# A change to a kernel

A Trainium2 kernel in Tile for eight cores. Each change is traced through the code before it is run; then its result is given, and at the end why.

## The inputs

From the reference program:

~~~python
D_MODEL = 1024
BATCH = 1
SEQ = 512
DEPTH = 2
CHUNK = 64
N_META = 16
EPS = 1e-6
GLA_HEADS = 4
GLA_DK = D_MODEL // 2 // GLA_HEADS
GLA_DV = D_MODEL // GLA_HEADS
GLA_GATE_RANK = 16
GLA_TAU = 16.0
S5_WIDTH = D_MODEL
S5_GROUP = 16
S5_GROUPS = S5_WIDTH // S5_GROUP
S5_STATE = 64
ATT_HEADS = 16
ATT_KV_HEADS = 2
ATT_HEAD_DIM = 64
ATT_GROUP = ATT_HEADS // ATT_KV_HEADS
WINDOW = 128
WINDOW_CHUNKS = WINDOW // CHUNK
BAND = N_META + WINDOW_CHUNKS * CHUNK
REL_BUCKETS = 32
REL_MAX_DIST = 128
N_BRANCH = 3
GLA_QK_W = GLA_HEADS * GLA_DK
GLA_V_W = GLA_HEADS * GLA_DV
ATT_Q_W = ATT_HEADS * ATT_HEAD_DIM
ATT_KV_W = ATT_KV_HEADS * ATT_HEAD_DIM
IN_SIZES = (GLA_QK_W, GLA_QK_W, GLA_V_W, GLA_GATE_RANK, GLA_V_W,
            S5_WIDTH, S5_WIDTH,
            ATT_Q_W, ATT_KV_W, ATT_KV_W, ATT_Q_W,
            N_BRANCH * D_MODEL)
IN_TOTAL = sum(IN_SIZES)
kernel_name = "hybrid_gla_s5_swa_parallel_gated"
~~~

The reference program's inputs, by name, type and shape, before any split over the cores:

~~~text
x: bfloat16 [1, 512, 1024]
meta_tokens: bfloat16 [16, 1024]
rel_bias: bfloat16 [32, 16]
norm_g: bfloat16 [2, 1024]
w_in: bfloat16 [2, 1024, 10512]
gla_w_a2: bfloat16 [2, 16, 512]
gla_b_a: bfloat16 [2, 512]
gla_norm_g: bfloat16 [2, 256]
s5_a_re: bfloat16 [2, 64, 64]
s5_a_im: bfloat16 [2, 64, 64]
s5_b_re: bfloat16 [2, 64, 64, 16]
s5_b_im: bfloat16 [2, 64, 64, 16]
s5_c_re: bfloat16 [2, 64, 16, 64]
s5_c_im: bfloat16 [2, 64, 16, 64]
s5_d: bfloat16 [2, 1024]
s5_log_dt: bfloat16 [2, 64]
s5_w_glu: bfloat16 [2, 1024, 1024]
attn_sinks: bfloat16 [2, 16]
w_gla_out: bfloat16 [2, 1024, 1024]
w_s5_out: bfloat16 [2, 1024, 1024]
w_attn_out: bfloat16 [2, 1024, 1024]
w_out: bfloat16 [2, 1024, 1024]
final_norm_g: bfloat16 [1024]
~~~

## The kernel

This version passes the check below. Parts that the changes do not touch are left out, as marked.

~~~python
import numpy as np
import ml_dtypes
import concourse.bass as bass
from concourse import mybir
F32 = mybir.dt.float32
BF = mybir.dt.bfloat16
HF = mybir.dt.float16
A = mybir.AluOpType
AF = mybir.ActivationFunctionType
AX = mybir.AxisListType
G8 = [list(range(8))]
ALL = ("core_a", "core_b", "hbm")
# ... lines 13 to 22 left out
COL = (0, 1, 3, 4, 2)
HCOL = (slice(0, 3), slice(3, 5))
# ... lines 25 to 72 left out
                tc.tile_pool(name="dr", bufs=1, space=bass.MemoryType.DRAM) as dr:
            build(tc, nc, ins, outs, wp, ap, tp, pc, pf, pt, ps, dr)
def build(tc, nc, ins, outs, wp, ap, tp, pc, pf, pt, ps, dr):
    V, S, P, T = nc.vector, nc.scalar, nc.gpsimd, nc.tensor
    def mm2(name="mm"):
        return pc.tile([128, 2, 512], F32, name=name, tag="pc")
    def mmh(name):
        return pc.tile([128, 2048], BF, name=name, tag="pc")
    def fill(name, dt=F32):
        return pf.tile([128, 512 if dt == F32 else 1024], dt, name=name, tag="fl")
    def bank(name, dt=F32):
# ... lines 84 to 89 left out
    def C(k, rows=128):
        o, n = co[k]
        return cst[0:rows, o:o + n]
# ... lines 93 to 104 left out
    line = ap.tile([128, 272], BF, name="line")
# ... lines 106 to 112 left out
        V.tensor_copy(out=rbx[:], in_=rb[:].unsqueeze(2).to_broadcast([32, 2, 64]))
        lp = sbank("lp")
        T.matmul(lp[:, 0:208], lhsT=rbx[:].rearrange("p h i -> p (h i)"), rhs=C("oh", 32), start=True, stop=True)
        V.tensor_copy(out=line[0:64, 64:272], in_=lp[0:64, 0:208])
        V.tensor_copy(out=line[64:128, 0:208], in_=lp[64:128, 0:208])
# ... lines 118 to 120 left out
    def bias_tiles(ld):
# ... lines 122 to 130 left out
        for hh, o in ((0, 64), (1, 0)):
            rs = slice(64 * hh, 64 * hh + 64)
# ... lines 133 to 135 left out
    identh_ = wp.tile([128, 128], HF, name="identh")
    P.tensor_copy(out=identh_[:], in_=ident)
    identh = identh_[:]
    idf = ap.tile([128, 128], F32, name="idf")
    P.tensor_copy(out=idf[:], in_=ident)
# ... lines 141 to 168 left out
    W = []
# ... lines 170 to 228 left out
    H = [ap.tile([128, 8, 278], HF, name="H0a", tag="Ha"), ap.tile([128, 8, 260], HF, name="H0b", tag="Hb")]
# ... lines 230 to 235 left out
    V.tensor_copy(out=gT[:], in_=gp[:, 0:8])
    for n in (4, 0, 1, 2, 3):
        rows, src = (128, xt[:, n, :]) if n < 4 else (16, xm[:])
        hf, c0 = ((0, 16), (0, 144), (1, 0), (1, 128), (0, 0))[n]
        tb = bank("tb", BF)
        for r in range(8):
            T.transpose(tb[:, r * 128:r * 128 + rows], src[:, r * 128:r * 128 + 128], ident[0:rows, 0:rows])
        V.tensor_tensor(out=H[hf][:, :, c0:c0 + rows], in0=tb[:].rearrange("p (r c) -> p r c", c=128)[:, :, 0:rows],
                        in1=gT[:].unsqueeze(2).to_broadcast([128, 8, rows]), op=A.mult)
        junk = ap.tile([128, 1024], BF, name=f"junk{n}", tag="sq")
        S.activation(out=junk[0:rows], in_=src, func=AF.Square, scale=1.0 / 32, accum_out=ss0[0:rows, COL[n]:COL[n] + 1])
    rt = ap.tile([128, 5], F32, name="rt")
    rB = ap.tile([128, L], F32, name="rB")
    def rstd(half, src):
        P.tensor_tensor(out=rt[:, HCOL[half]], in0=src, in1=neghalf[:, HCOL[half]], op=A.pow)
# ... lines 251 to 256 left out
    def rstd_bcast(half, o, en, hl=None):
# ... lines 258 to 260 left out
        for k in ks:
            rows = 16 if k == 4 else 128
            c = {4: 0, 0: 16, 1: 144, 2: 0, 3: 128}[k]
            T.matmul(rb[:, c:c + rows], lhsT=rh[0:rows, COL[k]:COL[k] + 1].to_broadcast([rows, 128]), rhs=ident[0:rows, 0:rows], start=True, stop=False)
            T.matmul(rb[:, c:c + rows], lhsT=rl[0:rows, COL[k]:COL[k] + 1].to_broadcast([rows, 128]), rhs=ident[0:rows, 0:rows], start=False, stop=True)
        return rb[:, 0:HALF[half][1]]
    h = ap.tile([128, L], F32, name="h")
    def residual():
# ... lines 269 to 272 left out
        S.copy(out=h[:, 16:528], in_=tb[:, 0:512])
        S.copy(out=h[:, 0:16], in_=tb[:, 512:528])
    par = ap.tile([128, 2, 16], F32, name="par")
    trig = ap.tile([128, 2, 16, 66], F32, name="trig")
    sinT, cosT = trig[:, 0], trig[:, 1]
# ... lines 278 to 289 left out
        V.tensor_copy(out=C1[:].rearrange("p g i -> p (g i)"), in_=cb[:, 0:128])
        V.tensor_copy(out=C2[0:64].rearrange("p g i -> p (g i)"), in_=cb[64:128, 0:128])
        V.tensor_copy(out=C2[64:128].rearrange("p g i -> p (g i)"), in_=cb[0:64, 0:128])
# ... lines 293 to 297 left out
        tc.add_manual_dep(a.ins, b.ins.name, mybir.DependencyInfo(mybir.DependencyClass.NoSync, mybir.DependencyReason.DATA), reason="activation table order")
    def angles(l_, en):
        ang = ap.tile([128, 2, 8, 66], F32, name=f"ang{l_}", tag="ang0")
        ktmp = ap.tile([128, 8, 66], F32, name=f"ktmp{l_}", tag=("e2", "scr1")[l_])
        ls = slice(8 * l_, 8 * l_ + 8)
        en.tensor_tensor(out=ang[:, 0], in0=f8_[:, ls].unsqueeze(2).to_broadcast([128, 8, 66]),
                               in1=C("iota").unsqueeze(1).to_broadcast([128, 8, 66]), op=A.mult)
        def rest():
# ... lines 306 to 313 left out
            sin_ = S.activation(out=trig[:, :, ls], in_=ang[:], func=AF.Sin, scale=TWO_PI)
            if l_ == 1:
                follow(sin_, su["after"])
            sh_.append(S.activation(out=cosT[:, ls], in_=cosT[:, ls], func=AF.Square))
# ... lines 318 to 323 left out
        P.tensor_copy(out=praw2[:], in_=praw[:].unsqueeze(2).to_broadcast([16, 2, 2, 64]))
# ... lines 325 to 330 left out
        V.tensor_copy(out=par[:].rearrange("p a b -> p (a b)"), in_=pb[:, 0:32])
# ... lines 332 to 334 left out
    def s5_tables():
# ... lines 336 to 340 left out
        S.activation(out=dt_[:], in_=ldt[:], func=AF.Exp)
        z, th = t16("z"), t16("th")
        V.tensor_tensor(out=z[:], in0=are, in1=dt_[:], op=A.mult)
        V.tensor_tensor(out=th[:], in0=aim, in1=dt_[:], op=A.mult)
        tz, r8 = t16("tz"), t16("r8")
        S.activation(out=tz[:], in_=z[:], func=AF.Tanh, scale=0.5)
        S.activation(out=r8[:], in_=z[:], func=AF.Exp, scale=8.0)
# ... lines 348 to 351 left out
        V.tensor_scalar(out=th[:], in0=th[:], scalar1=1.0 / (2 * np.pi), scalar2=None, op0=A.mult)
# ... lines 353 to 355 left out
        V.tensor_scalar(out=f8[:], in0=f[:], scalar1=8.0, scalar2=None, op0=A.mult)
        reduce_turns(f8[:], f8[:], kk[:])
        sn, sh = t16("sn"), t16("sh")
        S.activation(out=sn[:], in_=f[:], func=AF.Sin, scale=TWO_PI)
        shi_ = S.activation(out=sh[:], in_=f[:], func=AF.Sin, scale=TWO_PI / 2)
# ... lines 361 to 378 left out
        P.tensor_copy(out=dec8[:], in_=r8[:].unsqueeze(2).to_broadcast([128, 16, 66]))
# ... lines 380 to 384 left out
        P.tensor_copy(out=B2[0:64], in_=B1[64:128])
        P.tensor_copy(out=B2[64:128], in_=B1[0:64])
# ... lines 387 to 390 left out
        V.scalar_tensor_tensor(out=cm1[:], in0=sh[:], scalar=-2.0, in1=sh[:], op0=A.mult, op1=A.mult)
        V.tensor_tensor(out=ni[:], in0=mag[:], in1=sn[:], op=A.mult)
        yield
        V.scalar_tensor_tensor(out=nr[:], in0=cm1[:], scalar=1.0, in1=em1[:], op0=A.add, op1=A.mult)
        yield
        V.tensor_tensor(out=nr[:], in0=nr[:], in1=cm1[:], op=A.add)
# ... lines 397 to 399 left out
        P.tensor_tensor(out=cfr[:], in0=nr[:], in1=are, op=A.mult)
        yield
        P.tensor_tensor(out=t1[:], in0=ni[:], in1=aim, op=A.mult)
        yield
        P.tensor_tensor(out=cfr[:], in0=cfr[:], in1=t1[:], op=A.add)
        yield
        P.tensor_tensor(out=cfr[:], in0=cfr[:], in1=den[:], op=A.mult)
        yield
        P.tensor_tensor(out=cfi[:], in0=ni[:], in1=are, op=A.mult)
        yield
        P.tensor_tensor(out=t1[:], in0=nr[:], in1=aim, op=A.mult)
        yield
        P.tensor_tensor(out=cfi[:], in0=cfi[:], in1=t1[:], op=A.subtract)
        yield
        P.tensor_tensor(out=cfi[:], in0=cfi[:], in1=den[:], op=A.mult)
# ... lines 415 to 431 left out
        P.tensor_scalar(out=PR[:, :, 1:2], in0=nr[:].unsqueeze(2), scalar1=1.0, scalar2=None, op0=A.add)
        yield
        P.tensor_copy(out=PI[:, :, 1:2], in_=ni[:].unsqueeze(2))
# ... lines 435 to 445 left out
        P.tensor_scalar(out=pI[:], in0=pI[:], scalar1=nsgn, scalar2=None, op0=A.mult)
        yield
        s5_setup_a0(0)
        P.tensor_scalar(out=al[:], in0=PR[:], scalar1=sgn, scalar2=None, op0=A.mult)
        yield
        P.tensor_scalar(out=be[:], in0=PI[:], scalar1=-1.0, scalar2=None, op0=A.mult)
# ... lines 452 to 457 left out
    def s5_setup_a0(l):
        ls = slice(8 * l, 8 * l + 8)
        ta = ap.tile([128, 8, 16, 9], F32, name="cpa", tag="scr0")
        P.tensor_tensor(out=its(ta), in0=B1[:, l].unsqueeze(3).to_broadcast(shi), in1=pR[:, ls, :].unsqueeze(2).to_broadcast(shi), op=A.mult)
# ... lines 462 to 464 left out
        P.tensor_tensor(out=dm[:], in0=ident[0:16, 0:16].unsqueeze(1).to_broadcast([16, 8, 16]),
                        in1=d16[:, l].unsqueeze(2).to_broadcast([16, 8, 16]), op=A.mult)
        su["dm"] = dm
    def s5_setup_p(l):
        s5_dm(l)
        ls = slice(8 * l, 8 * l + 8)
        C1, C2 = c_parts(l)
        cc = ap.tile([128, 2, 8, 16, 9], F32, name="cc", tag="big0")
        P.tensor_tensor(out=cc[:, 0], in0=C2[:].unsqueeze(3).to_broadcast(sh4), in1=be[:, ls, :].unsqueeze(2).to_broadcast(sh4), op=A.mult)
        P.tensor_tensor(out=cc[:, 1], in0=C1[:].unsqueeze(3).to_broadcast(sh4), in1=al[:, ls, :].unsqueeze(2).to_broadcast(sh4), op=A.mult)
        CP = ap.tile([128, 8, 16, 9], BF, name=f"CP{l}", tag="CP")
        P.tensor_tensor(out=CP[:], in0=cc[:, 0], in1=cc[:, 1], op=A.add)
        su["CP"] = CP
    def s5_setup_w(l, after):
        ta = su[l]
        ls = slice(8 * l, 8 * l + 8)
        tb_ = ap.tile([128, 8, 16, 9], F32, name="cpb", tag="scr1")
        en = V if l == 0 else P
        m_ = en.tensor_tensor(out=its(tb_), in0=B2[:, l].unsqueeze(3).to_broadcast(shi), in1=pI[:, ls, :].unsqueeze(2).to_broadcast(shi), op=A.mult)
        if l == 0:
            follow(m_, after)
        Wn = ap.tile([128, 8, 16, 8], BF, name=f"Wn{l}", tag="Wn")
        en.tensor_tensor(out=Wn[:], in0=its(ta), in1=its(tb_), op=A.add)
        if l == 0:
            su[l] = (Wn, su["CP"])
        su["Wn"] = Wn
    def s5_setup_e():
        rest, cosine = angles(1, P)
        su["rest"] = rest(), cosine
        for _ in range(4):
            next(su["rest"][0])
        s5_setup_a0(1)
    def s5_setup_f(after):
        su["after"] = after
        next(su["rest"][0])
    def s5_setup_g0():
        s5_setup_w(1, None)
        su["rest"][1]()
    def s5_setup_g():
        l, ls = 1, slice(8, 16)
        C1, C2 = c_parts(1)
        tb2 = ap.tile([128, 8, 16, 9], F32, name="cpc", tag="scr2")
        P.tensor_tensor(out=tb2[:], in0=C2[:].unsqueeze(3).to_broadcast(sh4), in1=be[:, ls, :].unsqueeze(2).to_broadcast(sh4), op=A.mult)
        s5_dm(l)
        ta = ap.tile([128, 8, 16, 9], F32, name="cpd", tag="scr0")
        CP = ap.tile([128, 8, 16, 9], BF, name="CP1", tag="CP")
        m_ = V.tensor_tensor(out=ta[:], in0=C1[:].unsqueeze(3).to_broadcast(sh4), in1=al[:, ls, :].unsqueeze(2).to_broadcast(sh4), op=A.mult)
        su["cp"] = V.tensor_tensor(out=CP[:], in0=ta[:], in1=tb2[:], op=A.add)
        su[l] = (su["Wn"], CP)
    def s5_setup_b(l):
        Wn = su["Wn"]
        wb = mmh("wb")
        for g in range(8):
            T.transpose(wb[:, g * 128:g * 128 + 128], Wn[:, g].rearrange("p i t -> p (i t)"), ident)
        g1 = ap.tile([128, 8, 128], BF, name=f"G1{l}", tag="G1")
        g2 = ap.tile([128, 8, 128], BF, name=f"G2{l}", tag="G2")
        wbv = wb[:, 0:1024].rearrange("p (g n) -> p g n", n=128)
        S.copy(out=g1[:], in_=wbv)
        su["g2"] = V.tensor_copy(out=g2[:, :, 0:64], in_=wbv[:, :, 64:128])
        V.tensor_scalar(out=g2[:, :, 64:128], in0=wbv[:, :, 0:64], scalar1=-1.0, scalar2=None, op0=A.mult)
        G1.append(g1)
        G2.append(g2)
    def s5_setup_c(l):
        Wn, CP = su[l]
        dm = su["dm"]
        kp = mm2("kp")
        for g in range(8):
            T.matmul(kp[0:16, g // 4, (g % 4) * 128:(g % 4) * 128 + 128], lhsT=Wn[:, g, :, 7],
                     rhs=CP[:, g, :, 0:8], start=(g % 4 == 0), stop=False)
            if g % 4 == 3:
                T.matmul(kp[0:16, g // 4].rearrange("p (q s) -> p q s", s=8)[:, :, 0], lhsT=ident[0:16, 0:16],
                         rhs=dm[:, g - 3:g + 1].rearrange("p g i -> p (g i)"), start=False, stop=True)
        Kb = ap.tile([16, 2, 512], BF, name=f"Kb{l}", tag="Kb")
        S.copy(out=Kb[:], in_=kp[0:16])
        q1 = ap.tile([128, 8, 16, 8], BF, name=f"Q1{l}", tag="Wn")
        P.tensor_copy(out=q1[:], in_=CP[:, :, :, 1:9])
        Q1.append(q1)
        qq = ap.tile([128, 8, 16, 8], BF, name=f"Q2{l}", tag="Q2")
        q1_ = V.tensor_copy(out=qq[0:64], in_=CP[64:128, :, :, 1:9])
        q2_ = V.tensor_scalar(out=qq[64:128], in0=CP[0:64, :, :, 1:9], scalar1=-1.0, scalar2=None, op0=A.mult)
        if l == 0:
            follow(q1_, su["scan"])
            follow(q2_, su["scan"])
        Q2.append(qq)
        su[l] = Kb
    def s5_setup_d(l, h_):
        if h_ == 0:
            TT.append(ap.tile([128, 8, 128], BF, name=f"TT{l}", tag="TT"))
        tp_ = (fill if l == 0 else sbank)("ttp")
        for t in range(8):
            T.matmul(tp_[:].rearrange("p (q s) -> p q s", s=8)[:, :, t:8], lhsT=C("band", 16)[:, 7 - t:135 - t],
                     rhs=su[l][:, h_].rearrange("p (q s) -> p q s", s=8)[:, :, 0:8 - t], start=(t == 0), stop=(t == 7))
        S.copy(out=TT[l][:, 4 * h_:4 * h_ + 4].rearrange("p g c -> p (g c)"), in_=tp_[:])
    dSs = [dr.tile([128, 8, 66], BF, name=f"dSs{l_}") for l_ in range(2)]
    dYg = [dr.tile([128, 8, 66], BF, name=f"dYg{l_}") for l_ in range(2)]
    def regroup(t):
# ... lines 561 to 571 stand in the diff
    env.__dict__.update(locals())
    with tc.manual_schedule(engines={mybir.EngineType.PE, mybir.EngineType.Pool, mybir.EngineType.SP}):
        layer(env, 0)
        layer(env, 1)
def layer(e, l):
    tc, nc, ap, tp = e.tc, e.nc, e.ap, e.tp
    V, S, P, T = e.V, e.S, e.P, e.T
    mm2, bank, sbank, fill, C = e.mm2, e.bank, e.sbank, e.fill, e.C
    w, ident, identh, rt, rB = e.W[l], e.ident, e.identh, e.rt, e.rB
    H = e.H if l == 0 else e.Hn
    last = l == 1
    def at(shape, dt, name):
        return ap.tile(shape, dt, name=name, tag=name)
    def half(wt, name, hf, out, rhs=None, M=128, pool=fill, defer=False):
        a, n = HALF[hf]
        p = pool(f"{name}{hf}")
        for r in range(8):
            T.matmul(p[0:M, 0:n], lhsT=wt[:, r, 0:M], rhs=H[hf][:, r, 0:n] if rhs is None else rhs[hf][:, r, 0:n], start=(r == 0), stop=(r == 7))
        if defer:
            return lambda part=3: out(p, hf, slice(a, a + n), n, part)
        out(p, hf, slice(a, a + n), n)
    def open_x(outs, sems, stream):
        G.cm = tc.collective(replica_groups=G8, stream=stream, shared_outs=outs, sems=sems)
        G.cc, G.k = G.cm.__enter__(), 0
    def close_x():
        G.cm.__exit__(None, None, None)
    def gathers(pairs):
        for o, s_ in pairs:
            G.cc.remote_dma_broadcast_einops(o, s_, remote_sem=G.cc.sems[G.k], repeat="R p f -> S p R f")
            G.cc.wait_inc(G.cc.sems[G.k], 16, acquire=[o])
            G.k += 1
    def halves_of(t):
        return [t[:, 0:8 * 272].rearrange("p (r n) -> p r n", r=8), t[:, 8 * 272:8 * 528].rearrange("p (r n) -> p r n", r=8)]
    G = K()
    def branch_x():
        ya = at([128, 8 * 528], BF, "gat0")
        G.yAll = [ya[:, 0:8 * 264].rearrange("p (r n) -> p r n", r=8), ya[:, 8 * 264:].rearrange("p (r n) -> p r n", r=8)]
        G.aAll = halves_of(at([128, 8 * 528], BF, "gat1"))
        G.gAll = halves_of(at([128, 8 * 528], BF, "gat2"))
        G.sAll = halves_of(ap.tile([128, 8 * 528], BF, name="sAll", tag="big0"))
        G.ssA = at([128, 8, 5], F32, "ssA")
        open_x(G.yAll + G.aAll + G.gAll + G.sAll + [G.ssA[:]], 9, "q")
    G.decx = ap.tile([128, 64, 8], F32, name="decx", tag="decx")
    def norm_a(hf):
        if l == 0:
            o = e.ss0[:, HCOL[hf]]
            V.tensor_scalar(out=o, in0=o, scalar1=1e-6, scalar2=None, op0=A.add)
            e.rstd(hf, o)
        else:
            nn = 3 - hf
            sm_ = at([128, 3], F32, f"ssum{hf}")
            d = V.tensor_reduce(out=sm_[:, 0:nn], in_=e.Hs[hf][:].rearrange("p r k -> p k r"), axis=AX.X, op=A.add)
            e.rstd(hf, sm_[:, 0:nn])
            if hf == 1:
                e.chain[:] = [1, d, d]
                e.load_in(1, w, ("gg", "ag", "sg", "m0"))
    def norm_b(hf):
        S.copy(out=rB[:, HALF[hf][0]:HALF[hf][0] + HALF[hf][1]], in_=e.rstd_bcast(hf, rt, V))
    Kd = at([128, L], HF, "Kd")
    def out_x(p, hf, sl, n, part):
        if part & 1:
            V.tensor_tensor(out=e.alr[0:16, sl], in0=p[64:80, 0:n], in1=rB[64:80, sl], op=A.mult)
        if part & 2:
            V.tensor_tensor(out=Kd[0:64, sl], in0=p[0:64, 0:n], in1=rB[0:64, sl], op=A.mult)
    def kd():
        for a, n in HALF:
            P.tensor_copy(out=Kd[64:128, a:a + n], in_=Kd[0:64, a:a + n])
    Ss = at([128, 8, 66], BF, "Ss")
    def out_si(p, hf, sl, n, part):
        V.tensor_tensor(out=Ss[:, :, sl.start // 8:sl.stop // 8], in0=p[:, 0:n].rearrange("p (n t) -> p t n", t=8),
                        in1=rB[:, sl].rearrange("p (n t) -> p t n", t=8), op=A.mult)
    bg = None
    def drip(n):
        for _ in range(n):
            if bg is not None:
                next(bg, None)
    Qbd = e.Qbd
    def out_aq(p, hf, sl, n):
        o = 16 if hf == 0 else 0
        for hh in range(2):
            rs = slice(64 * hh, 64 * hh + 64)
            V.scalar_tensor_tensor(out=Qbd[rs, 4 * hf:4 * hf + 4, rs], in0=p[rs, o:o + 256].rearrange("p (c i) -> p c i", i=64), scalar=0.125,
                                   in1=rB[rs, sl.start + o:sl.stop].rearrange("p (c i) -> p c i", i=64), op0=A.mult, op1=A.mult)
            if hf == 0:
                V.scalar_tensor_tensor(out=Qbd[rs, 8, rs], in0=p[rs, 0:64], scalar=0.125, in1=rB[rs, 0:64], op0=A.mult, op1=A.mult)
    U = at([128, 8, 66], BF, "U")
    def s5_up():
        q = nc.sync if l == 0 else nc.gpsimd
        q.dma_start(out=e.dSs[l][:], in_=Ss[:])
        ud = q.dma_start(out=U[:], in_=e.regroup(e.dSs[l]))
        if not last:
            e.load_late()
        if last:
            e.chain[:] = [1, ud, ud]
            e.load_in(1, w, ("m1", "m2"))
            e.load_out(1, w)
    la = at([128, 5, 128], BF, "la")
    dec = at([128, 9], F32, "dec")
    ktM = at([16, 128], HF, "ktM")
    ktM2 = at([16, 128], HF, "ktM2")
    eM2 = at([16, 128], F32, "eM2")
    ee = at([128, 5, 128], F32, "ee")
    def gla_la():
        lb = [sbank("lb0"), sbank("lb1")]
        for n in range(5):
            rows, t0 = (128, 16 + 128 * n) if n < 4 else (16, 0)
            dst = lb[0][:, n * 128:n * 128 + 128] if n < 4 else lb[1][0:16, 0:128]
            T.matmul(dst, lhsT=e.alr[:, t0:t0 + rows], rhs=e.wa2[:, l, :], start=True, stop=True)
        sp_ = S.activation(out=la[:, 0:4].rearrange("p n d -> p (n d)"), in_=lb[0][:], func=AF.Softplus, scale=-1.0)
        if l == 0:
            e.follow(sp_, e.sh_[-1])
        return S.activation(out=la[0:16, 4], in_=lb[1][0:16, 0:128], func=AF.Softplus, scale=-1.0)
    def gla_rp():
        decx = G.decx
        rp = [sbank("rp0"), sbank("rp1")]
        for n in range(5):
            rows = 128 if n < 4 else 16
            dst = rp[0][:, n * 128:n * 128 + 128] if n < 4 else rp[1][0:16, 0:128]
            T.matmul(dst, lhsT=C("rev")[0:rows, 0:rows], rhs=la[0:rows, n, :], start=True, stop=True)
        T.matmul(rp[1][0:16, 256:384], lhsT=C("rev")[0:16, 0:16], rhs=la[0:16, 4, :], start=True, stop=False)
        T.matmul(rp[1][0:16, 256:384], lhsT=C("ind")[:, 0:1].to_broadcast([128, 16]), rhs=la[:, 0, :], start=False, stop=True)
        for n in range(4):
            T.matmul(rp[1][:, 128 + 2 * n:130 + 2 * n], lhsT=la[:, n, :], rhs=C("ind"), start=True, stop=True)
        S.activation(out=ee[0:16, 4], in_=rp[1][0:16, 0:128], func=AF.Exp, scale=-1.0 / 16)
        S.activation(out=eM2[:], in_=rp[1][0:16, 256:384], func=AF.Exp, scale=-1.0 / 16)
        S.activation(out=ee[:, 0:4].rearrange("p n d -> p (n d)"), in_=rp[0][:], func=AF.Exp, scale=-1.0 / 16)
        S.activation(out=dec[:, 1:8], in_=rp[1][:, 129:136], func=AF.Exp, scale=-1.0 / 16)
        S.activation(out=decx[:, :, 1:8], in_=dec[:, 1:8].unsqueeze(1).to_broadcast([128, 64, 7]), func=AF.Copy)
    cosT = e.cosT[:, 8 * l:8 * l + 8, :].rearrange("p (a g) n -> p a (g n)", a=2)
    sinT = e.sinT[:, 8 * l:8 * l + 8, :].rearrange("p (a g) n -> p a (g n)", a=2)
    zc = at([128, 8, 66], BF, "zc")
    zs = at([128, 8, 66], BF, "zs")
    def s5_scan():
        D1 = mm2("D1")
        for g in range(8):
            T.matmul(D1[:, g // 4, (g % 4) * 66:(g % 4) * 66 + 66], lhsT=e.G1[l][:, g], rhs=U[:, g], start=True, stop=True)
        e1 = at([128, 2, 264], F32, "e1")
        e2 = at([128, 2, 264], F32, "e2")
        V.tensor_tensor(out=e1[:], in0=D1[:, :, 0:264], in1=cosT, op=A.mult)
        for a, pl in ((0, fill), (1, fill)):
            D2 = pl(f"D2{a}")
            for g in range(4):
                T.matmul(D2[:, g * 66:g * 66 + 66], lhsT=e.G2[l][:, 4 * a + g], rhs=U[:, 4 * a + g], start=True, stop=True)
            V.tensor_tensor(out=e2[:, a], in0=D2[:, 0:264], in1=sinT[:, a], op=A.mult)
        V.tensor_tensor(out=e1[:], in0=e1[:], in1=e2[:], op=A.add)
        ys = at([128, 2, 264], F32, "ys")
# ... lines 718 to 724 stand in the diff
    def tok(n):
        rows, hf, c0 = (128, n // 2, (16, 144, 0, 128)[n]) if n < 4 else (16, 0, 0)
        pk = bank("pk")
        for r in range(8):
            T.matmul(pk[0:rows, 0:320], lhsT=H[hf][:, r, c0:c0 + rows], rhs=w.tok[:, r, :], start=(r == 0), stop=(r == 7))
        sc = rt[0:rows, COL[n]:COL[n] + 1]
        S.activation(out=vs[0:rows, n], in_=pk[0:rows, 128:256], func=AF.Copy, scale=sc)
        S.activation(out=Va[0:rows, n], in_=pk[0:rows, 256:320].unsqueeze(1).to_broadcast([rows, 2, 64]), func=AF.Copy, scale=sc)
# ... lines 733 to 740 stand in the diff
        else:
            V.scalar_tensor_tensor(out=ktM[:], in0=pk[0:16, 0:128], scalar=sc, in1=ee[0:16, 4], op0=A.mult, op1=A.mult)
            V.scalar_tensor_tensor(out=ktM2[:], in0=pk[0:16, 0:128], scalar=sc, in1=eM2[:], op0=A.mult, op1=A.mult)
    Yg = at([128, 8, 66], BF, "Yg")
    yS = at([128, L], BF, "yS")
    exps = []
    def s5_y():
        Y = mm2("Y")
        for g in range(8):
            a, o = g // 4, (g % 4) * 66
            T.matmul(Y[:, a, o:o + 66], lhsT=e.TT[l][:, g], rhs=U[:, g], start=True, stop=False)
            T.matmul(Y[:, a, o + 1:o + 66], lhsT=e.Q1[l][:, g].rearrange("p i s -> p (i s)"), rhs=zc[:, g, 0:65], start=False, stop=False)
            T.matmul(Y[:, a, o + 1:o + 66], lhsT=e.Q2[l][:, g].rearrange("p i s -> p (i s)"), rhs=zs[:, g, 0:65], start=False, stop=True)
        e.marks[0] = gel = S.activation(out=Yg[:].rearrange("p (a g) n -> p a (g n)", a=2), in_=Y[:, :, 0:264], func=AF.Gelu_apprx_tanh)
        if exps:
            tc.add_manual_dep(gel.ins, exps[-1].ins.name, mybir.DependencyInfo(mybir.DependencyClass.NoSync, mybir.DependencyReason.DATA), reason="keep the exponential table")
        nc.sync.dma_start(out=e.regroup(e.dYg[l]), in_=Yg[:])
    def s5_yp():
        yAll = G.yAll
        dv = e.dYg[l][:]
        for a in range(2):
            nc.sync.dma_start(out=yS[:, 264 * a:264 * a + 264], in_=bass.AP(dv.tensor, dv.offset + 264 * a, [[528, 128], [1, 264]]))
        return [(yAll[a], yS[:, 264 * a:264 * a + 264]) for a in range(2)]
    mx = at([128, 9], F32, "mx")
    nm = at([128, 9], F32, "nm")
    sm = at([128, 9], F32, "sm")
    es = at([128, 9], F32, "es")
    rd = at([128, 9], F32, "rd")
    Pn = at([128, 9, 144], HF, "Pn")
    sk = e.sink[:, l:l + 1]
    def att_p(b):
        if b == 0:
            G.Pf = ap.tile([128, 9, 144], F32, name="Pf", tag="scr2")
        Pf = G.Pf
        sp = mm2("sp")[:, 0] if b == 1 else fill("sp")
        for j in range(3):
            c = 3 * b + j
            o = j * 144
            bt = e.bias["m" if c == 8 else ("0" if c == 0 else ("1" if c == 1 else ("o" if c % 2 else "e")))]
            q = Qbd[:, c, :]
            if c == 8:
                ks = [(0, 0, 16)]
            elif c == 0:
                ks = [(0, 0, 80)]
            elif c == 1:
                ks = [(0, 0, 144)]
            elif c % 2:
                ks = [(0, 0, 16), (16, 16 + 64 * (c - 1), 128)]
            else:
                ks = [(0, 0, 16), (16, 16 + 64 * c, 64), (80, 16 + 64 * (c - 1), 64)]
            T.matmul(sp[:, o:o + 144], lhsT=ident, rhs=bt[:], start=True, stop=False)
            for i, (d, s0, n) in enumerate(ks):
                T.matmul(sp[:, o + d:o + d + n], lhsT=q, rhs=Kd[:, s0:s0 + n], start=False, stop=(i == len(ks) - 1))
        bs = slice(3 * b, 3 * b + 3)
        V.tensor_reduce(out=mx[:, bs], in_=sp[:, 0:432].rearrange("p (c k) -> p c k", k=144), axis=AX.X, op=A.max)
        V.tensor_scalar(out=nm[:, bs], in0=mx[:, bs], scalar1=sk, scalar2=-1.0, op0=A.max, op1=A.mult)
        for j in range(3):
            c = 3 * b + j
            S.activation(out=Pf[:, c], in_=sp[:, j * 144:j * 144 + 144], func=AF.Exp, bias=nm[:, c:c + 1], accum_out=sm[:, c:c + 1])
        exps.append(S.activation(out=es[:, bs], in_=nm[:, bs], func=AF.Exp, bias=sk))
        V.tensor_tensor(out=rd[:, bs], in0=sm[:, bs], in1=es[:, bs], op=A.add)
        V.reciprocal(out=rd[:, bs], in_=rd[:, bs])
        P.tensor_tensor(out=Pn[:, bs], in0=Pf[:, bs], in1=rd[:, bs].unsqueeze(2).to_broadcast([128, 3, 144]), op=A.mult)
    sil = {}
    def silu2(name, hf, after=None, defer=False):
        if name not in sil:
            sil[name] = at([128, L], HF, "s_" + name)
        s = sil[name]
        def out(p, hf, sl, n):
            x = tp.tile([128, 272], F32, name="gx")
            th = tp.tile([128, 272], F32, name="th")
            m_ = V.tensor_tensor(out=x[:, 0:n], in0=p[:, 0:n], in1=rB[:, sl], op=A.mult)
            if after is not None:
                e.follow(m_, after)
            S.activation(out=th[:, 0:n], in_=x[:, 0:n], func=AF.Tanh, scale=0.5)
            fin_ = lambda: V.scalar_tensor_tensor(out=s[:, sl], in0=th[:, 0:n], scalar=1.0, in1=x[:, 0:n], op0=A.add, op1=A.mult)
            if not defer:
                fin_()
            box.append(fin_)
        box = []
        half(getattr(w, name), "p_" + name, hf, out)
        return box[0]
    qT = at([128, L], HF, "qT")
    def out_gq(p, hf, sl, n):
        V.scalar_tensor_tensor(out=qT[:, sl], in0=p[:, 0:n], scalar=float(128 ** -0.5), in1=rB[:, sl], op0=A.mult, op1=A.mult)
    st0 = at([128, 128], BF, "st0")
    def gla_d0():
        G.st = ap.tile([128, 128, 8], BF, name="st", tag="st")
        d0 = sbank("d0")
        T.matmul(d0[:, 0:128], lhsT=ktM[:], rhs=vs[0:16, 4], start=True, stop=True)
        S.copy(out=st0[:], in_=d0[:, 0:128])
    def gla_dp(a):
        dp = bank(f"dp{a}")
# ... lines 834 to 840 stand in the diff
                             data1=dp[:], initial=0.0, op0=A.mult, op1=A.add)
    PT = at([128, 8, 128], HF, "PT")
    PTm = at([16, 9, 128], HF, "PTm")
    ga = at([128, L], BF, "g_att")
    def att_t():
        b1, b2 = sbank("b1", HF), sbank("b2", HF)
        for c in range(8):
            T.transpose(b1[:, c * 128:c * 128 + 128], Pn[:, c, 16:144], identh)
        S.copy(out=PT[:].rearrange("p c q -> p (c q)"), in_=b1[:])
        for c in range(8):
            T.transpose(b2[0:16, c * 128:c * 128 + 128], Pn[:, c, 0:16], identh)
        V.tensor_copy(out=PTm[:, 0:8].rearrange("p c q -> p (c q)"), in_=b2[0:16, :])
    def att_t2():
        b3 = sbank("b3", HF)
        T.transpose(b3[0:16, 0:128], Pn[:, 8, 0:16], identh)
        V.tensor_copy(out=PTm[:, 8], in_=b3[0:16, 0:128])
    def att_o(k, hook=None):
        sa = sil["ag"]
        aAll = G.aAll
        Vm = Va[0:16, 4].rearrange("p a d -> p (a d)")
        for a in range(2):
            O = bank(f"O{a}")
            T.matmul(O[:], lhsT=Vm, rhs=PTm[:, 4 * a:4 * a + 4].rearrange("p c q -> p (c q)"), start=True, stop=False)
            for c in range(4 * a, 4 * a + 4):
                vt = (Va if c % 2 else Vb)[:, c // 2].rearrange("p a d -> p (a d)")
                dst = O[:, (c % 4) * 128:(c % 4) * 128 + 128]
                T.matmul(dst, lhsT=vt, rhs=PT[:, c], start=False, stop=(c % 4 == 3))
            Ov = O[:].rearrange("p (c q) -> p c q", q=128)
            t0 = 16 + 256 * a
            for hh in range(2):
                rs = slice(64 * hh, 64 * hh + 64)
                m_ = V.scalar_tensor_tensor(out=ga[rs, t0:t0 + 256].rearrange("p (c i) -> p c i", i=64), in0=Ov[rs, :, rs], scalar=0.5,
                                       in1=sa[rs, t0:t0 + 256].rearrange("p (c i) -> p c i", i=64), op0=A.mult, op1=A.mult)
                if 2 * a + hh >= k:
                    e.follow(m_, e.marks[1])
            if a == 0 and hook is not None:
                hook()
        om = sbank("om")
        T.matmul(om[:, 0:128], lhsT=Vm, rhs=PTm[:, 8], start=True, stop=True)
        for hh in range(2):
            rs = slice(64 * hh, 64 * hh + 64)
            m_ = V.scalar_tensor_tensor(out=ga[rs, 0:16], in0=om[rs, 64 * hh:64 * hh + 16], scalar=0.5, in1=sa[rs, 0:16], op0=A.mult, op1=A.mult)
            if k < 9:
                e.follow(m_, e.marks[1])
        return [(aAll[i], ga[:, a:a + n]) for i, (a, n) in enumerate(HALF)]
    gs = at([128, L], BF, "g_s5")
    def s5_glu():
        ssg = sil["sg"]
        yAll = G.yAll
        yo = ap.tile([128, 2, 264], F32, name="yo", tag="ys")
        sAll = G.sAll
        p = mm2("p_glu")
        for hf in range(2):
            for r in range(8):
                T.matmul(p[:, hf, 0:264], lhsT=w.glu[:, r, :], rhs=yAll[hf][:, r, :], start=(r == 0), stop=(r == 7))
        for hf in range(2):
            tg = tp.tile([128, 272], F32, name="th")
            S.activation(out=tg[:, 0:264], in_=p[:, hf, 0:264], func=AF.Tanh, scale=0.5)
            m_ = V.scalar_tensor_tensor(out=yo[:, hf], in0=tg[:, 0:264], scalar=1.0, in1=yS[:, 264 * hf:264 * hf + 264], op0=A.add, op1=A.mult)
        yov = yo[:].rearrange("p a (t n) -> p (a t) n", n=66)
        for a, n in HALF:
            V.scalar_tensor_tensor(out=gs[:, a:a + n].rearrange("p (n t) -> p t n", t=8), in0=yov[:, :, a // 8:(a + n) // 8], scalar=0.25,
                                   in1=ssg[:, a:a + n].rearrange("p (n t) -> p t n", t=8), op0=A.mult, op1=A.mult)
        gathers([(sAll[i], gs[:, a:a + n]) for i, (a, n) in enumerate(HALF)])
    gg = at([128, L], BF, "g_gla")
    og = at([128, L], F32, "og")
    rg = at([128, 5], F32, "rg")
    ssm = at([128, 5], F32, "ssm")
    def gla_o(hf):
        sgate = sil["gg"]
        a0, n0 = HALF[hf]
        sq = at([128, 272], BF, f"sq{hf}")
        o = bank(f"o{hf}")
        for c in (range(5) if hf == 0 else range(5, 9)):
            t0, n = (0, 16) if c == 0 else (16 + 64 * (c - 1), 64)
            T.matmul(o[:, t0 - a0:t0 - a0 + n], lhsT=(st0[:] if c == 0 else G.st[:, :, c - 1]), rhs=qT[:, t0:t0 + n], start=True, stop=True)
        e.marks[3] = S.activation(out=sq[:, 0:n0], in_=o[:, 0:n0], func=AF.Square)
        V.scalar_tensor_tensor(out=og[:, a0:a0 + n0], in0=o[:, 0:n0], scalar=0.5, in1=sgate[:, a0:a0 + n0], op0=A.mult, op1=A.mult)
        return sq
    def gla_ss(sqs):
        sst = sbank("sst")
        for k in range(5):
            c, hf, c0 = COL[k], (0, 0, 1, 1, 0)[k], (16, 144, 0, 128, 0)[k]
            T.matmul(sst[:, c:c + 1], lhsT=sqs[hf][:, c0:c0 + 128], rhs=C("ones")[:, 0:1], start=True, stop=True)
        V.tensor_scalar(out=ssm[:], in0=sst[:, 0:5], scalar1=128e-6, scalar2=None, op0=A.add)
# ... lines 926 to 930 left out
        V.tensor_tensor(out=ssw[:], in0=ssA[:], in1=e.pair[:].unsqueeze(2).to_broadcast([128, 8, 5]), op=A.mult)
        e.marks[1] = V.tensor_reduce(out=rg[:], in_=ssw[:].rearrange("p r k -> p k r"), axis=AX.X, op=A.add)
        P.tensor_tensor(out=rg[:], in0=rg[:], in1=e.neghalf[:, 0:5], op=A.pow)
    def gla_h():
        G.hl = e.rstd_split(slice(0, 5), rg, V)
# ... lines 936 to 942 left out
    tm = [at([128, L], HF, f"tm{j}") for j in range(3)]
    def gate(j, hf, pool=fill):
        def out(p, hf, sl, n):
            x = tp.tile([128, 272], F32, name="gx")
            V.tensor_tensor(out=x[:, 0:n], in0=p[:, 0:n], in1=rB[:, sl], op=A.mult)
            S.activation(out=tm[j][:, sl], in_=x[:, 0:n], func=AF.Tanh, scale=0.5)
# ... lines 949 to 969 left out
    def tail(htok):
# ... lines 971 to 983 left out
        hf_ = ap.tile([128, 512], F32, name="hf", tag="ys")
        rtf = at([128, 4], F32, "rtf")
        with tc.collective(replica_groups=G8, stream="y", shared_outs=mAll + fAll + sAl, sems=9) as cc:
            def send(k, dst, src):
                cc.remote_dma_broadcast_einops(dst, src, remote_sem=cc.sems[k], repeat="R p f -> S p R f")
# ... lines 989 to 996 left out
            for hf in range(2):
                sl = slice(16 + 256 * hf, 272 + 256 * hf)
# ... lines 999 to 1004 left out
                for k, (n0, nn) in enumerate(pieces):
                    if n0 // 2 != hf:
                        continue
                    c = slice(16 + 128 * n0, 16 + 128 * (n0 + nn))
# ... lines 1009 to 1013 left out
            def head(k):
# ... lines 1015 to 1019 left out
                c = slice(128 * n0, 128 * (n0 + nn))
                V.scalar_tensor_tensor(out=hf_[:, c], in0=fb[:, 0:128 * nn], scalar=0.5, in1=htok[:].rearrange("p n c -> p (n c)")[:, c], op0=A.mult, op1=A.add)
                for n in range(n0, n0 + nn):
                    jk = tp.tile([128, 128], F32, name="jk", tag="th")
                    S.activation(out=jk[:], in_=hf_[:, 128 * n:128 * n + 128], func=AF.Square, scale=1.0 / 32, accum_out=ssf[:, n:n + 1])
            def message(k):
                n0, nn = pieces[k]
                c = slice(128 * n0, 128 * (n0 + nn))
# ... lines 1028 to 1121 left out
    if l == 0:
# ... lines 1123 to 1152 left out
        P.tensor_copy(out=e.gown[:], in_=e.gownb[:])
        P.tensor_scalar(out=e.ghalf[:], in0=e.gownb[:], scalar1=0.5, scalar2=None, op0=A.mult)
        branch_x()
        py = s5_yp()
# ... lines 1157 to 1178 left out
        hg = ap.tile([128, L], F32, name="hg", tag="ys")
        P.tensor_scalar(out=hg[:], in0=e.h[:], scalar1=e.gown[:], scalar2=None, op0=A.mult)
# ... lines 1181 to 1187 left out
    else:
# ... lines 1189 to 1209 left out
        py = s5_yp()
# ... lines 1211 to 1234 left out
        S.copy(out=htok[:].rearrange("p n c -> p (n c)"), in_=hb[:])
# ... lines 1236 to 1239 left out
    if last:
# ... lines 1241 to 1243 left out
    else:
# ... lines 1245 to 1261 left out
        def out_wo(p, hf, sl, n):
# ... lines 1263 to 1265 left out
            S.activation(out=hs[:, sl], in_=e.h[:, sl], func=AF.Square, scale=1.0 / 32)
# ... lines 1267 to 1284 left out
~~~

## The check

Each version is built for the chip and then run in the instruction-level simulator with its race detector on. The run must end, and the outputs must be finite and agree with the reference within bounds. A version can fail by a data race, a semaphore race, a deadlock, NaN or inf, wrong values, a read of memory that it has not written, or a refusal by the build. The simulator fills memory that was never written with NaN and refuses most reads of bytes that still belong to an earlier tile. Tile gives a tile its slot at its first write; tiles of one tag take their slots in the order in which the code first writes them, while other ready work may be reordered; a deadlock over slots is found when the kernel is built. The race detector takes semaphore waits and drains, with what follows from them, as order. Queue order serves between TensorE's matmuls and transposes, except in the row-tile case below; on another engine it does not order a compute instruction's write after an earlier compute instruction's read, whatever the distance. It also counts as data races, when nothing orders them, two engines on one PSUM bank and 32-partition quadrant, reads included; two matmuls from different row tiles of one tiling mode into one bank and quadrant; and two Pool instructions in which different Q7 cores both read or both write the same 16 partitions, the cores being counted from each operand's start partition. A wait on an engine's compute instruction covers its earlier compute instructions. Most reads of SBUF or PSUM bytes last written under another tensor's name are refused, padding included.

## Change 1, to the kernel above

~~~diff
--- before.py
+++ after.py
@@ -561,11 +561,10 @@
         v = t[:]
         return bass.AP(v.tensor, v.offset, [[66, 128], [16 * 528, 8], [1, 66]])
     Qbd = ap.tile([128, 9, 128], HF, name="Qbd")
-    ktE = ap.tile([128, 4, 128], HF, name="ktE")
-    ktO = ap.tile([128, 4, 128], HF, name="ktO")
+    kt = ap.tile([128, 4, 128], HF, name="kt")
     Vb = ap.tile([128, 5, 2, 64], HF, name="Vb")
     alr = ap.tile([17, L], HF, name="alr")
-    for t in (Qbd, ktE, ktO, Vb):
+    for t in (Qbd, Vb):
         P.memset(t[:], 0.0)
     P.memset(alr[:], 1.0)
     env = K()
@@ -718,7 +717,7 @@
         e.su["scan"] = V.tensor_tensor_scan(out=ys[:].rearrange("p a b -> p (a b)"), data0=e.dec8[:, 8 * l:8 * l + 8, :].rearrange("p g n -> p (g n)"),
                              data1=e1[:].rearrange("p a b -> p (a b)"), initial=0.0, op0=A.mult, op1=A.add)
         V.tensor_tensor(out=zc[:].rearrange("p (a g) n -> p a (g n)", a=2), in0=ys[:], in1=cosT, op=A.mult)
-        V.tensor_tensor(out=zs[:].rearrange("p (a g) n -> p a (g n)", a=2), in0=ys[:], in1=sinT, op=A.mult)
+        (P if last else V).tensor_tensor(out=zs[:].rearrange("p (a g) n -> p a (g n)", a=2), in0=ys[:], in1=sinT, op=A.mult)
     vs = at([128, 5, 128], HF, "vs")
     Va = at([128, 5, 2, 64], HF, "Va")
     Vb = e.Vb
@@ -733,8 +732,7 @@
         return lambda: tok_k(n, rows, pk, sc)
     def tok_k(n, rows, pk, sc):
         if n < 4:
-            V.scalar_tensor_tensor(out=e.ktE[0:64, n], in0=pk[0:64, 0:128], scalar=sc[0:64], in1=ee[0:64, n], op0=A.mult, op1=A.mult)
-            r_ = V.scalar_tensor_tensor(out=e.ktO[64:128, n], in0=pk[64:128, 0:128], scalar=rt[64:128, COL[n]:COL[n] + 1], in1=ee[64:128, n], op0=A.mult, op1=A.mult)
+            r_ = V.scalar_tensor_tensor(out=e.kt[:, n], in0=pk[:, 0:128], scalar=sc, in1=ee[:, n], op0=A.mult, op1=A.mult)
             P.tensor_copy(out=Vb[0:64, n], in_=Va[0:64, n])
             P.tensor_copy(out=Vb[64:128, n + 1], in_=Va[64:128, n])
             return r_
@@ -834,7 +832,8 @@
         dpv = dp[:].rearrange("p (v c) -> p v c", c=8)
         vsl = slice(64 * a, 64 * a + 64)
         for c in range(8):
-            T.matmul(dpv[:, :, c], lhsT=(e.ktO if c % 2 else e.ktE)[:, c // 2], rhs=vs[:, c // 2, vsl], start=True, stop=(c > 0))
+            hs_ = slice(64 * (c % 2), 64 * (c % 2) + 64)
+            T.matmul(dpv[:, :, c], lhsT=e.kt[hs_, c // 2], rhs=vs[hs_, c // 2, vsl], start=True, stop=(c > 0))
             if c == 0:
                 T.matmul(dpv[:, :, 0], lhsT=ktM2[:], rhs=vs[0:16, 4, vsl], start=False, stop=True)
         V.tensor_tensor_scan(out=G.st[:, 64 * a:64 * a + 64].rearrange("p v c -> p (v c)"), data0=G.decx[:].rearrange("p v c -> p (v c)"),
~~~

### Trace

1. The hunks in order.
- Allocation: `ktE` and `ktO`, each [128, 4, 128] HF, become one `kt` of the same shape, and the zero memset loop keeps only `Qbd` and `Vb`.
- `s5_scan`: the multiply that writes `zs` from `ys` and `sinT` goes to Pool when `last`, else stays on Vector.
- `tok_k`: two Vector writes of 64 partitions become one of 128 partitions into `kt[:, n]`, reading the PSUM tile `pk`, `rt` and `ee`.
- `gla_dp`: the chunk matmuls contract over 64 partitions, `hs_`, of `kt` and `vs`, instead of 128 of a zero-padded operand. They write the PSUM tile `dp`, one `bank`.

2. Allocation. Does any byte of `kt` go unwritten before it is read? `tok_k` writes `e.kt[:, n]` over partitions 0 to 127 and 128 columns for n = 0..3, which is the whole tile. `gla_dp` reads `c // 2` = 0, 0, 1, 1, 2, 2, 3, 3. Every read slot has a write under the name `kt`, so the dropped memset leaves no hole. The old padding zeros were needed because an even chunk contracted over all 128 partitions; with 64-partition operands they are not. `env.__dict__.update(locals())` carries `kt` to `e.kt`. Space shrinks by one tile, 1024 bytes per partition.

3. `zs` on Pool. Operands: `ys` is F32 in SBUF, [128, 2, 264]; `sinT` is a slice of `trig`, F32 in SBUF, viewed as (a, g n) = 2 × 264; the output is BF in SBUF. Pool touches no PSUM here, so the operands are legal. `ys` comes from the Vector scan and is read by Vector for `zc` and by Pool for `zs`; Tile draws the cross-engine waits from the accesses. Two engines both reading `ys` is harmless in SBUF.

4. Could Pool's fixed order wedge on it? Pool stands in the `manual_schedule` set, so the `zs` multiply blocks later Pool work until the scan is done. The scan needs `D1`, `D2`, `U`, `G1`, `G2` and the tables. In layer 1 `U` comes by `nc.gpsimd` DMAs issued in `s5_up`, and `zs` is read by `s5_y`. The order of the layer 1 calls is in lines left out, so a cycle cannot be read from the print; within `s5_scan` itself, every producer it lists is written above the new instruction. Later `yo` reuses tag `ys`, and its first write then waits for a Pool read as well, which is already traced earlier. No cycle is shown.

5. `tok_k`. In0 is `pk[:, 0:128]` in PSUM, in1 is `ee[:, n]` in SBUF, the scalar `sc` is `rt[0:128, COL[n]:COL[n]+1]`. One tensor input from PSUM, which is within the limit the Trainium skill gives on the PSUM page. `rows` is 128 for n < 4, so `sc` has 128 partitions. `ee[:, 0:4]` is written by the exponential over all 128 partitions. Values: partitions 0..63 get the former `ktE` values and 64..127 the former `ktO` values, using the same `rt` column. The arithmetic agrees.

6. `gla_dp`, values first. For c = 0, `hs_` = 0:64, slot 0; c = 1, `hs_` = 64:128, slot 0; c = 4, `hs_` = 0:64, slot 2; c = 7, `hs_` = 64:128, slot 3. `vs` is sliced on the same partitions, so lhsT and rhs start together, at 0 or 64, which is a legal start. The output is [128, 64] per c, step 8, inside one bank. Each sum equals the old one, whose other 64 terms were zeros. The flags are unchanged: c = 0 has start=True, stop=False, then the `ktM2` matmul accumulates on column 0, and c = 1 begins with start=True after that group is done. Clearing bits then loses nothing if the order holds.

7. Does the order hold? The row tile comes from where the operands start in SBUF. c = 0 has K = 64 at partition 0, that is rows 0..63; c = 1 has K = 64 at partition 64, rows 64..127. Both use 64-row tiles, one tiling mode, at different row positions. Both write `dp` on all 128 output partitions, so all four quadrants of the same bank. The Trainium skill's PSUM page states that different row tiles cannot access one PSUM bank at the same time, that software must synchronise them, and that such writes into one bank and quadrant raise a collision.

8. Does something order them? Between c = 0 and c = 1 stands the `ktM2` matmul, K = 16 at partition 0, on the same queue; it gives no semaphore wait. Between c = 1 and c = 2 nothing stands at all: rows 64..127 then rows 0..63, both into `dp`. The same holds for 2 and 3, and on to 6 and 7. Two TensorE instructions get only queue order from Tile, which does not serve across row tiles. `gla_dp` prints no manual dependency, and a NoSync edge would not be a wait. The next reader, `V.tensor_tensor_scan`, waits only after the last matmul.

9. Was this pair absent before? The replaced line used `e.ktE` or `e.ktO` over 128 partitions, a full-height tile every time, with `ktM2` at row 0 beside it. So row position 64 enters `dp` only with this change. It occurs for every `a` for which `gla_dp` runs, in both layers, so seven changes of row tile per call.

10. Weighing. Hunks one and three close on full writes of `kt`; the `zs` move closes on legal SBUF operands and traced waits, with only the unseen call order unread. The row-tile conflict in `dp` needs no special schedule: PE issues the matmuls back to back, as written, and nothing separates them. The results themselves would come out equal if ordered, so the forecast is that the race detector reports the bank `dp` between an even and an odd chunk matmul.

Verdict before the run: it fails with a data race (chance of passing: 4 in 100).

### Result

The version failed with a data race.

~~~text
concourse.bass_interp.WorkerRaceCondition: Worker process crashed during simulation: 1 (exit code 1), 2 (exit code 1), 3 (exit code 1), 4 (exit code 1), 5 (exit code 1), 6 (exit code 1), 7 (exit code 1), 8 (exit code 1)
Worker 1 raised bass_rust.PsumBankConflict: PSUM bank conflict (core 0): PE WRITE(dp0_876) and the earlier PE WRITE(dp0_876) both use PSUM bank 4, partitions 0-31, and nothing orders them: the earlier instruction is PE instruction #522 and engine PE is only synchronized with PE instructions through #474. PSUM collision: two Tensor Engine matmuls from different row tiles (stationary operands at SBUF partitions 0 and 64, tiling mode 64x128) write the same PSUM bank quadrant (partitions 0-127 and 0-127) without ordering. The PE array runs different row tiles of one tiling mode concurrently; on tr [cut]
Prior Instruction I-877 :  PE Matmult out=[dt.float32@dp0_876_set:[[512, 128], [8, 64]]] in=[dt.float16@vs_319_set:[[640, 64], [1, 64]], dt.float16@kt_299_set:[[512, 64], [1, 128]]] start_tensor_calc=True stop_tensor_calc=False tile_size=(64, 128) tile_position=(0, 0) ldweights=False  layer=timed_kernel
Current Instruction I-879 :  PE Matmult out=[dt.float32@dp0_876_set+1:[[512, 128], [8, 64]]] in=[dt.float16@vs_319_set+40960:[[640, 64], [1, 64]], dt.float16@kt_299_set+32768:[[512, 64], [1, 128]]] start_tensor_calc=True stop_tensor_calc=True tile_size=(64, 128) tile_position=(64, 0) ldweights=False  layer=timed_kernel
Prior Instruction Traceback:
File "kernel.py", line 74, in kernel
build(tc, nc, ins, outs, wp, ap, tp, pc, pf, pt, ps, dr)
File "kernel.py", line 573, in build
layer(env, 0)
File "kernel.py", line 1144, in layer
gla_dp(0)
File "kernel.py", line 836, in gla_dp
T.matmul(dpv[:,
~~~

## Trying a fix

Steps 7 and 8 found it: I-877 is c = 0 at tile_position (0, 0), I-879 is c = 1 at (64, 0), both writing dp0_876 in bank 4, while PE is synchronized only through #474. The repair must supply a wait wherever the row tile changes.

~~~diff
--- before.py
+++ after.py
@@ -832,5 +832,7 @@
         dpv = dp[:].rearrange("p (v c) -> p v c", c=8)
         vsl = slice(64 * a, 64 * a + 64)
-        for c in range(8):
+        for c in (0, 2, 4, 6, 1, 3, 5, 7):
+            if c == 1:
+                V.tensor_copy(out=dpv[:, 0:1, 1], in_=dpv[:, 0:1, 6])
             hs_ = slice(64 * (c % 2), 64 * (c % 2) + 64)
             T.matmul(dpv[:, :, c], lhsT=e.kt[hs_, c // 2], rhs=vs[hs_, c // 2, vsl], start=True, stop=(c > 0))
~~~

Even chunks now precede odd ones, leaving one row-tile change. The Vector copy reads what c = 6 wrote and writes an element that c = 1 overwrites with start=True, so semaphore waits run from PE to Vector and back. No group is open there and no tile is added. The risks are a wait in PE's fixed order, which needs only earlier matmuls, and a fault in the unrun `zs` move on Pool; both look small. Chance of passing: 85 in 100.

The patched version passed the check.

The run confirms the reordered chunks and the Vector copy as a cure under the check; the patched version was not run on a chip. The change is kept whole. In exchange, PE waits for Vector once per `gla_dp` call. The wait that the repair "must supply" is one way only: row tiles that write different PSUM banks need none. Of the forecast's "needs only earlier matmuls": the copy also stands behind earlier Vector work in its queue. The `zs` move passed alongside, not alone.

## Why change 1 failed

The rule, from the message and the Trainium skill's PSUM page, is that different row tiles of one tiling mode may run at once, and software must order their writes to one bank and quadrant; queue order does not serve there.

The kernel before the change was safe because `ktE` and `ktO` were 128 partitions tall, so every chunk matmul used the full-height tile at row 0.

A chip can be harmed too: that page measured status 1004 for such writes at four or more fp32 columns, and each matmul here writes 64. This kernel on a chip: not run.

The trace in hindsight. The forecast before the first run was right. Step 7 decided it, by taking the row tile from the operands' start partitions, and step 8 added that queue order is the only order. Step 4 rested on left-out call order; the patched version keeps `(P if last else V).tensor_tensor` for `zs` and passed, which settles that doubt for the check. The failing run stopped at the first pair, so it says nothing of the later pairs, `gla_dp(1)` and layer 1 in step 9; in the patched version they share the one mended loop and passed.

To carry over. When a change puts matmuls on different row tiles of one tiling mode, as with halves at partitions 0 and 64, check whether any two of them write one PSUM bank and quadrant with no wait between them, because queue order does not separate row tiles. Zero padding that looks wasteful may be what keeps the tile full height.
